# A change to a kernel

A Trainium2 kernel in Tile. Each change is traced through the code before it is run; then its result is given, and at the end why.

## The inputs

From the reference program:

~~~python
D_MODEL = 1024
BATCH = 1
SEQ = 256
DEPTH = 2
HEAD_DIM = 64
Q_BLOCK = 128
ROPE_THETA = 10000.0
EPS = 1e-6
NSA_HEADS = 8
NSA_KV_GROUPS = 2
NSA_CMP_LEN = 32
NSA_CMP_STRIDE = 16
NSA_CMP_HIDDEN = 128
NSA_SEL_LEN = 64
NSA_SEL_TOPK = 16
NSA_WINDOW = 512
FORCE_SCORE = 1e9
NSA_WIDTH = NSA_HEADS * HEAD_DIM
NSA_KV_WIDTH = NSA_KV_GROUPS * HEAD_DIM
FOX_HEADS = 8
FOX_WIDTH = FOX_HEADS * HEAD_DIM
MEM_LEN = 256
MEM_HEADS = 4
MEM_HEAD_DIM = 128
MEM_WIDTH = MEM_HEADS * MEM_HEAD_DIM
N_BRANCH = 3
IN_SPLITS = (NSA_WIDTH, 6 * NSA_KV_WIDTH, 3 * NSA_HEADS, NSA_WIDTH,
             3 * FOX_WIDTH, FOX_HEADS, FOX_WIDTH,
             MEM_WIDTH, MEM_WIDTH,
             N_BRANCH * D_MODEL)
IN_WIDTH = sum(IN_SPLITS)
kernel_name = 'hybrid_nsa_fox_memory_block'
_drawn_inputs = setup_inputs
def setup_inputs(seed: int = 0) -> dict:
    key = jax.random.key(seed)
    ks = jax.random.split(key, 24)
    f32 = jnp.float32
    L = DEPTH
    def nrm(k, shape, scale):
        return jax.random.normal(k, shape, f32) * scale
    def gain(k, shape):
        return 1.0 + 0.05 * jax.random.normal(k, shape, f32)
    cmp_in = NSA_CMP_LEN * HEAD_DIM
    return {
        'x': nrm(ks[0], (BATCH, SEQ, D_MODEL), 1.0),
        'mem': nrm(ks[1], (BATCH, MEM_LEN, D_MODEL), 1.0),
        'norm_g': gain(ks[2], (L, D_MODEL)),
        'mem_norm_g': gain(ks[3], (L, D_MODEL)),
        'w_in': nrm(ks[4], (L, D_MODEL, IN_WIDTH), D_MODEL ** -0.5),
        'nsa_q_norm': gain(ks[5], (L, HEAD_DIM)),
        'nsa_k_norm': gain(ks[6], (L, 3, HEAD_DIM)),
        'cmp_pe_k': nrm(ks[7], (L, NSA_CMP_LEN, HEAD_DIM), 0.1),
        'cmp_w1_k': nrm(ks[8], (L, cmp_in, NSA_CMP_HIDDEN), cmp_in ** -0.5),
        'cmp_w2_k': nrm(ks[9], (L, NSA_CMP_HIDDEN, HEAD_DIM), NSA_CMP_HIDDEN ** -0.5),
        'cmp_pe_v': nrm(ks[10], (L, NSA_CMP_LEN, HEAD_DIM), 0.1),
        'cmp_w1_v': nrm(ks[11], (L, cmp_in, NSA_CMP_HIDDEN), cmp_in ** -0.5),
        'cmp_w2_v': nrm(ks[12], (L, NSA_CMP_HIDDEN, HEAD_DIM), NSA_CMP_HIDDEN ** -0.5),
        'fox_q_norm': gain(ks[13], (L, HEAD_DIM)),
        'fox_k_norm': gain(ks[14], (L, HEAD_DIM)),
        'fox_f_bias': jax.random.uniform(ks[15], (L, FOX_HEADS), f32, 1.0, 4.0),
        'mem_q_norm': gain(ks[16], (L, MEM_HEAD_DIM)),
        'mem_k_norm': gain(ks[17], (L, MEM_HEAD_DIM)),
        'w_mem_kv': nrm(ks[18], (L, D_MODEL, 2 * MEM_WIDTH), D_MODEL ** -0.5),
        'w_branch_a': nrm(ks[19], (L, NSA_WIDTH, D_MODEL), NSA_WIDTH ** -0.5),
        'w_branch_b': nrm(ks[20], (L, FOX_WIDTH, D_MODEL), FOX_WIDTH ** -0.5),
        'w_branch_m': nrm(ks[21], (L, MEM_WIDTH, D_MODEL), MEM_WIDTH ** -0.5),
        'w_out': nrm(ks[22], (L, D_MODEL, D_MODEL), D_MODEL ** -0.5),
    }
def setup_inputs(seed=0):
    import zlib
    import numpy as np
    out = dict(_drawn_inputs(seed))
    spreads = {}
    factors = {'norm_g': 3.022,
     'mem_norm_g': 8.0,
     'nsa_q_norm': 8.0,
     'nsa_k_norm': 8.0,
     'cmp_pe_k': 8.0,
     'cmp_pe_v': 4.378,
     'fox_q_norm': 8.0,
     'fox_k_norm': 8.0,
     'mem_q_norm': 8.0,
     'mem_k_norm': 8.0}
    for name, (base, spread) in spreads.items():
        noise = np.random.default_rng([zlib.crc32(name.encode()), seed]).standard_normal(out[name].shape)
        drawn = base * np.exp(spread * noise) if base else spread * noise
        out[name] = __import__('jax').numpy.asarray(drawn.astype(out[name].dtype))
    for name, factor in factors.items():
        out[name] = (out[name] * factor).astype(out[name].dtype)
    return out
~~~

## The kernel

This version passes the check below. Parts that the changes do not touch are left out, as marked.

~~~python
from contextlib import ExitStack
import numpy as np
import concourse.bass as bass
import concourse.tile as tile
from concourse import mybir
from concourse._compat import with_exitstack
F32 = mybir.dt.float32
F32R = mybir.dt.float32r
AF = mybir.ActivationFunctionType
ALU = mybir.AluOpType
AXX = mybir.AxisListType.X
D = 1024
T = 256
NT = 2
NEG = -1e30
EPS = 1e-6
C_Q, C_K1, C_K2, C_SA = 0, 512, 896, 1304
# ... lines 18 to 24 stand in the diff
    inv = (10000.0 ** (-np.arange(half, dtype=np.float32) / np.float32(half))).astype(np.float32)
    ang = np.arange(T, dtype=np.float32)[:, None] * inv[None, :]
    cos, sin = np.cos(ang).astype(np.float32), np.sin(ang).astype(np.float32)
    cos2 = np.concatenate([cos, cos], 1).reshape(NT, 128, 64).transpose(1, 0, 2)
    sin2 = np.concatenate([-sin, sin], 1).reshape(NT, 128, 64).transpose(1, 0, 2)
    ident = np.eye(128, dtype=np.float32)
    p = np.arange(128)
    ntri = -(p[:, None] <= p[None, :]).astype(np.float32)
    even = (p[:, None] == 2 * np.arange(64)[None, :]).astype(np.float32)
    odd = (p[:, None] == 2 * np.arange(64)[None, :] + 1).astype(np.float32)
    t = np.arange(T).reshape(NT, 128).T
    n = np.arange(15)
    cmask = np.where(16 * n[None, None, :] + 31 <= t[:, :, None], 0.0, NEG).astype(np.float32)
    bmask = 0.5 * (p[:, None] // 16 == np.arange(8)[None, :]).astype(np.float32)
    cm = np.where(p[None, :] <= p[:, None], 0.0, NEG).astype(np.float32)
    parts = [ident, cos2, sin2, ntri, even, odd, cmask, bmask, cm]
    cst = np.concatenate([a.reshape(128, -1) for a in parts], 1).astype(np.float32)
    return np.ascontiguousarray(cst)
def bcast(ap, parts, offset, n):
    return bass.AP(tensor=ap.tensor, offset=ap.offset + offset, ap=[[0, parts], [1, n]])
@with_exitstack
def hybrid_kernel(ctx: ExitStack, tc, I, cst_d, out_d):
    nc = tc.nc
    sb = ctx.enter_context(tc.tile_pool(name="sb", bufs=1))
    ps = ctx.enter_context(tc.tile_pool(name="ps", bufs=1, space=bass.MemoryType.PSUM))
    def S(shape, tag, bufs=1, dt=F32):
        return sb.tile(shape, dt, tag=tag, name=tag, bufs=bufs)
    def bank(tag, bufs):
        return lambda: ps.tile([128, 512], F32, tag=tag, name=tag, bufs=bufs)
    pmm, pS, pT, pO = bank("mm", 3), bank("S", 2), bank("T", 2), bank("O", 1)
    def T2():
        return S([128, 520], "t2", bufs=4)
    def SQ():
        return S([128, 512], "sq")
    def split_rows(w, c0, n):
        k = w.shape[0]
        return [[w[r:r + 256, c0:c0 + n]] for r in range(0, k, 256)]
# ... lines 62 to 68 stand in the diff
            for nm in ORDER:
                if nm == "K2":
                    out += [a + b for a, b in zip(split_rows(w, C_K2, 408), split_rows(w, C_F, 8))]
                elif nm == "SA":
                    out += [a + ["grd"] for a in split_rows(w, C_SA, 512)]
                elif nm == "FK":
                    for a, b in zip(split_rows(w, COL[nm], 512), cw):
                        out += [a, b]
                elif nm == "MG":
                    out += split_rows(w, C_MG, 512) + split_rows(w, C_MG + 512, 512)
                else:
                    out += split_rows(w, COL[nm], 384 if nm == "K1" else 512)
            for i, nm in enumerate("abm"):
                if i:
                    out += split_rows(w, C_MG + i * D, 512) + split_rows(w, C_MG + i * D + 512, 512)
                for n in (0, 512):
                    wb = I[f"w_branch_{nm}"][l]
                    if i == 0:
                        out += [[wb[g * 256 + r:g * 256 + r + 128, n:n + 512] for g in range(2)] for r in (0, 128)]
                    else:
                        out += split_rows(wb, n, 512)
            o0, o1 = split_rows(I["w_out"][l], 0, 512), split_rows(I["w_out"][l], 512, 512)
            out += o0[:2] + o1[:2] + o0[2:] + o1[2:]
            if l == 0:
                out += mkv(1)
        return out
    W = stream()
    loaded, parts = [], []
    RAW, LEAD = 4, 2
    gates = {}
    def gate(dst, src):
        nc.gpsimd.tensor_copy(dst[0:1, 0:1], src[0:1, 0:1])
    def load_w():
        if len(loaded) == len(W):
            return
        spec = [c for c in W[len(loaded)] if c != "grd"]
        raw = S([128, 1024], "wraw", bufs=RAW)
        if len(loaded) in gates:
            gate(raw, gates[len(loaded)])
        if spec[0].shape[0] == 128:
            v, n = raw.rearrange("p (k f) -> p k f", k=2), 512
            for g, c in enumerate(spec):
                nc.sync.dma_start(v[g * 64:(g + 1) * 64], c.rearrange("(k d) f -> d k f", d=64))
            loaded.append((v, n))
            return
        if spec[0].shape[0] == 1024:
            v, n = raw.rearrange("p (k f) -> p k f", k=8), 128
        else:
            v, n = raw.rearrange("p (k f) -> p k f", k=2), sum(c.shape[1] for c in spec)
        c0 = 0
        if not loaded:
            for j in range(2):
                nc.sync.dma_start(v[:, j], spec[0][j * 128:(j + 1) * 128])
            spec = []
            n = 512
        for c in spec:
            nc.sync.dma_start(v[:, :, c0:c0 + c.shape[1]], c.rearrange("(k p) f -> p k f", p=128))
            c0 += c.shape[1]
        loaded.append((v, n))
    def split_w():
# ... lines 129 to 132 left out
        wh = S([128, 1024], "whi", bufs=3, dt=F32R).rearrange("p (k f) -> p k f", k=k)
        wl = S([128, 1024], "wlo", bufs=3, dt=F32R).rearrange("p (k f) -> p k f", k=k)
        if "grd" in W[len(parts)]:
# ... lines 136 to 140 left out
            parts.append((wh, wl, n))
            return
        for j in (slice(0, 1), slice(1, 2)) if not parts else (slice(0, k),):
            nc.scalar.activation(wh[:, j, :n], v[:, j, :n], AF.Copy)
            nc.vector.tensor_tensor(wl[:, j, :n], v[:, j, :n], wh[:, j, :n].bitcast(F32), op=ALU.subtract)
        parts.append((wh, wl, n))
    used = [0]
    def next_w():
        q = used[0]
        used[0] += 1
        while len(parts) < min(q + 1 + LEAD, len(W)):
            while len(loaded) < min(len(parts) + RAW, len(W)) and len(loaded) <= len(parts):
                load_w()
# ... lines 154 to 157 left out
    within = []
    done_ = set()
    def later(d, fn):
        conts.append((clock[0] + d, fn))
# ... lines 162 to 166 left out
    def hand_out(left):
        for _ in range(-(-len(small) // left)):
            small.pop(0)()
    def put(*fns):
        def f():
            for fn in fns:
                fn()
        if lump[0]:
            f()
        else:
            small.append(f)
    def put_T(blocks, then):
        q = []
        def one(i, b):
            if i == 0:
                q.append(pT())
            b = b()
            nc.tensor.transpose(q[0][0:b.shape[1], i * 128:(i + 1) * 128], b, ident)
        for i, b in enumerate(blocks):
            put(lambda i=i, b=b: one(i, b), *([lambda: then(q[0])] if i == len(blocks) - 1 else []))
    def tick():
        flush()
        clock[0] += 1
        unit_step()
        due = [c for c in conts if c[0] <= clock[0]]
        conts[:] = [c for c in conts if c[0] > clock[0]]
        for _, fn in due:
            fn()
    def unit_step():
        t_, p_ = pipe
        pipe[1], pipe[0] = t_, None
        if units and done_.issuperset(units[0].deps):
            u_ = units.pop(0)
            u_.scores()
            pipe[0] = u_
        if p_:
            p_.product()
        if t_:
            t_.transpose()
    def mark(k):
        done_.add(k)
    def need(k):
        for _ in range(60):
            if k in done_:
                flush()
# ... lines 212 to 218 stand in the diff
            ts = slice(t * 128, (t + 1) * 128)
            o_ = pp[t][:, :n]
            for k in range(2):
                kg = g * 2 + k
                for i, (a, w_) in enumerate(((hi, wh), (lo, wh), (hi, wl))):
                    mi = nc.tensor.matmul(o_, a[:, kg, ts], w_[:, k, :n], start=(kg == 0 and i == 0),
                                          stop=(last and k == 1 and i == 2))
                    if small:
                        with tc.issue_after(mi.ins):
# ... lines 228 to 234 stand in the diff
    def gemm(act, kk, consume, between=None, bank=None):
        bank = bank or pmm
        pp = [bank(), bank()]
        for g in range(kk // 2):
            gemm_steps(act, pp, g, g == kk // 2 - 1, consume)
            if between:
                between(g)
    cst = S([128, cst_d.shape[1]], "cst")
    mrow0 = S([128, NT, D], "big")
    def mem_cols(mrow, g):
        cs = slice(g * 256, (g + 1) * 256)
        nc.sync.dma_start(mrow[:, :, cs], I["mem"][0].rearrange("(t p) d -> p t d", p=128)[:, :, cs])
    grow = [S([16, 128], "tm", bufs=2) for i in range(2)]
    for i, nm in enumerate(("mem_norm_g", "norm_g")):
        nc.scalar.dma_start(grow[i], I[nm].rearrange("l (k p) -> (l k) p", p=128))
    nc.gpsimd.memset(cst[:, 0:128], 1.0)
# ... lines 251 to 272 stand in the diff
    def take(n):
        off[0] += n
        return cst[:, off[0] - n:off[0]]
    ident = take(128)
    cos = take(128).rearrange("p (t d) -> p t d", t=2)
    sin = take(128).rearrange("p (t d) -> p t d", t=2)
    ntri = take(128)
    sel = [take(64), take(64)]
    cmask = take(30).rearrange("p (t n) -> p t n", t=2)
    bmask = take(8)
    cm = take(128)
    mhalf = S([128, 16], "mhalf")
    nc.gpsimd.memset(mhalf, -0.5)
    nones = ntri[:, 127:128].to_broadcast([128, 128])
    x = [S([128, D], f"x{t}") for t in range(NT)]
    gk = S([128, 32], "gk")
    def gain_cols(i):
        gp = pT()
        nc.tensor.transpose(gp[:, 0:16], grow[i], ident[0:16, 0:16])
        nc.vector.tensor_copy(gk[:, i * 16:i * 16 + 16], gp[:, 0:16])
    gain_cols(0)
    evq = [0]
    def evac(dst, src):
        evq[0] += 1
        if evq[0] % 2:
            nc.scalar.activation(dst, src, AF.Copy)
        else:
            nc.vector.tensor_copy(dst, src)
    def b3(ap, nh, w):
        return ap[:, :, None].to_broadcast([ap.shape[0], nh, w])
    def heads(p, n):
        return p.rearrange("p (h d) -> p h d", h=n)
    def rstd_of(ss, width, tag, scale=1.0):
        n = ss.shape[1]
        r = S([128, n], tag, bufs=4)
# ... lines 308 to 312 left out
    def ss_heads(src, nh, w, scale=1.0):
        sq = SQ()[:, :nh * w]
        ss = S([128, 8], "ss", bufs=6)[:, :nh]
        if nh <= 4:
            for h in range(nh):
                k = slice(h * w, (h + 1) * w)
# ... lines 319 to 329 left out
    def act_pair(kk, tag):
        return [S([128, kk * T], tag + hl, bufs=2, dt=F32R).rearrange("p (k t) -> p k t", k=kk) for hl in "hl"]
    def to_T(dst, src, t, k0, scale=1.0):
        hi, lo = dst[:2]
        ts = slice(t * 128, (t + 1) * 128)
        put_T([lambda k=k: src[:, k * 128:(k + 1) * 128] for k in range(4)],
              lambda q: split_evac(hi[:, k0:k0 + 4, ts], lo[:, k0:k0 + 4, ts], q.rearrange("p (k t) -> p k t", k=4), scale))
    ev = []
    def to_T_scaled(dst, src, g, gain, then=lambda: None):
        hi, lo = dst[:2]
        def out(q):
            for k in range(2):
                kg, s = g * 2 + k, q[:, k * 256:(k + 1) * 256]
                gc = gain[:, kg:kg + 1]
                ev[:] = [nc.scalar.activation(hi[:, kg, :], s, AF.Copy, scale=gc)]
                nc.vector.scalar_tensor_tensor(lo[:, kg, :], s, gc, hi[:, kg, :].bitcast(F32), op0=ALU.mult,
                                               op1=ALU.subtract)
            then()
        put_T([lambda k=k, t=t: src(t)[:, (g * 2 + k) * 128:(g * 2 + k + 1) * 128] for k in range(2) for t in range(NT)], out)
    def rope(dst, src, nh, Ct, St, eng=None):
        tmp = heads(T2()[:, :nh * 64], nh)
        nc.vector.tensor_tensor(dst, src, Ct, op=ALU.mult)
        nc.vector.tensor_tensor(tmp[:, :, 0:32], src[:, :, 32:64], St[:, :, 0:32], op=ALU.mult)
        nc.vector.tensor_tensor(tmp[:, :, 32:64], src[:, :, 0:32], St[:, :, 32:64], op=ALU.mult)
        (eng or nc.gpsimd).tensor_tensor(dst, dst, tmp, op=ALU.add)
    def tb(ap, nh):
        return ap[:, None, :].to_broadcast([128, nh, 64])
    def mem_load():
        mrow = S([128, NT, D], "big")
        for g in range(4):
            mem_cols(mrow, g)
        return mrow
    def mem_norm(l, mrow):
        mT = act_pair(8, "aT")
        for g in range(4):
            def f(g=g):
                to_T_scaled(mT, lambda t: mrow[:, t, :], g, gk[:, l * 8:l * 8 + 8],
                            lambda: mark("mem") if g == (3 if l else 0) else None)
# ... lines 368 to 377 stand in the diff
        with tc.issue_after(ev[0].ins):
            for t in range(NT):
                ss = S([128, 1], "ssx", bufs=4)
                nc.scalar.activation(S([128, D], "t4", bufs=2), mrow[:, t, :], AF.Square, accum_out=ss)
                res.append(rstd_of(ss, D, "rm"))
    def mem_kv(l, mT, rm):
        KT = [S([128, 4, T], f"mK{i}", dt=F32R) for i in range(2)]
        V = [S([128, NT, 512], f"mV{i}", dt=F32R) for i in range(2)]
        def on_k(t, p):
            ss = ss_heads(p, 4, 128, scale=rm[t])
            r = rstd_of(ss, 128, "rmk", rm[t])
            def s1():
                kn = T2()[:, :512]
                nc.vector.tensor_tensor(heads(kn, 4), heads(p, 4), b3(r, 4, 128), op=ALU.mult)
                def s2():
                    ts = slice(t * 128, (t + 1) * 128)
                    put_T([lambda h=h: kn[:, h * 128:(h + 1) * 128] for h in range(4)],
                          lambda q: split_evac(KT[0][:, :, ts], KT[1][:, :, ts], q.rearrange("p (h t) -> p h t", h=4)))
                later(1 + t, s2)
            later(1, s1)
# ... lines 398 to 405 stand in the diff
            self.left, self.done, self.O = n, done, None
        def add(self, cols, lhsT, rhs):
            def f():
                first = self.O is None
                if first:
                    self.O = pO()
                nc.tensor.matmul(self.O[0:lhsT.shape[1], cols], lhsT, rhs, start=first, stop=False,
                                 skip_group_check=True)
            put(f)
        def close(self):
            self.left -= 1
            if self.left == 0:
                add = small.pop()
                put(add, lambda: self.done(self.O))
    class Unit:
        fox = False
        def __init__(self, deps, score, groups, diag, gate, order, product):
            self.deps = deps
            self.score, self.groups, self.diag, self.gate, self.order, self.prod = score, groups, diag, gate, order, product
        def scores(self):
            box = []
            def bank():
                if not box:
                    box.append(pS())
                return box[0]
            self.score(bank)
            mm = small.pop()
            put(mm, lambda: self.softmax(box[0]))
        def softmax(self, sp):
            if self.diag:
                v = self.diag(sp)
                c_ = [128, v.shape[1], 128]
                nc.vector.tensor_tensor(v, v, cm[:, None, :].to_broadcast(c_), op=ALU.add)
            m = S([128, 4], "m", bufs=4)
            d = S([128, 4], "d", bufs=4)
            self.P = S([128, 512], "P", bufs=2)
            n = 0
            for o_, w, c in self.groups:
                nc.vector.tensor_reduce(m[:, n:n + c], heads(sp[:, o_:o_ + w * c], c), axis=AXX, op=ALU.max, negate=True)
                for i in range(c):
                    k = slice(o_ + i * w, o_ + (i + 1) * w)
                    nc.scalar.activation(self.P[:, k], sp[:, k], AF.Exp, bias=m[:, n:n + 1], accum_out=d[:, n:n + 1])
                    n += 1
            d = d[:, :n]
            nc.vector.reciprocal(d, d)
            if self.gate is not None:
                g = self.gate()
                dg = d if len(g.shape) == 2 else heads(d, g.shape[1])
                nc.vector.tensor_tensor(dg, dg, g, op=ALU.mult)
            n = 0
            for o_, w, c in self.groups:
                P3 = heads(self.P[:, o_:o_ + w * c], c)
                nc.gpsimd.tensor_tensor(P3, P3, b3(d[:, n:n + c], c, w), op=ALU.mult)
                n += c
        def transpose(self):
            w = 128 * len(self.order)
            def out(q):
                self.PT = [S([128, 512], tag, bufs=2, dt=F32R)[:, :w] for tag in ("PTh", "PTl")]
                split_evac(self.PT[0], self.PT[1], q[:, :w])
            put_T([lambda b=b: self.P[:, b * 128:(b + 1) * 128] for b in self.order], out)
        def product(self):
            self.prod(*self.PT)
    def fold(dst, O, rows, cols=slice(0, 512)):
        tm = S([128, 512], "tm", bufs=2)[0:64, :cols.stop - cols.start]
        nc.scalar.activation(tm, O[64:128, cols], AF.Copy)
        nc.vector.tensor_tensor(dst[rows], O[0:64, cols], tm, op=ALU.add)
    kc2 = S([128, 2, 2, 16], "kcT", dt=F32R)
    nc.gpsimd.memset(kc2.bitcast(F32), 0.0)
    kcT = [kc2[:, :, i, :] for i in range(2)]
# ... lines 475 to 493 stand in the diff
                nc.sync.dma_start(cst[:, 128:], cst_d[:, 128:])
            nc.sync.dma_start(sm[:, 0:64], bcast(I["nsa_q_norm"], 128, l * 64, 64))
# ... lines 496 to 514 stand in the diff
        Ct = S([128, NT, 3, 64], "Ct")
        St = S([128, NT, 3, 64], "St")
        def tables():
            nc.gpsimd.tensor_tensor(fg, gcol[:, 0:1], gcol[:, 1:2], op=ALU.mult)
            nc.gpsimd.tensor_scalar(fg, fg, 0.125, None, op0=ALU.mult)
            nc.gpsimd.tensor_tensor(mg, gcol[:, 2:3], gcol[:, 3:4], op=ALU.mult)
            nc.gpsimd.tensor_scalar(mg, mg, 128.0 ** -0.5, None, op0=ALU.mult)
            for i, a in enumerate((0, 2, 3)):
                gv = g4[:, a, :]
                for t in range(NT):
# ... lines 525 to 531 stand in the diff
            for t in range(NT):
                ss = S([128, 1], "ssx", bufs=4)
                with tc.issue_after(ev[0].ins):
                    nc.scalar.activation(xn[t], x[t], AF.Square, accum_out=ss)
                r = rstd_of(ss, D, "rx")
                later(1 if l == 0 else 1 + t,
                      lambda t=t, r=r: nc.vector.tensor_scalar(xn[t], x[t], r, None, op0=ALU.mult))
            for g in range(4):
                later((1 if l == 0 else 3) + g, lambda g=g: to_T_scaled(hT, lambda t: xn[t], g, gk[:, 16 + l * 8:24 + l * 8]))
            later(4 if l == 0 else 6, lambda: mark(("h", l)))
        later(4 if l == 0 else 1, norm_x)
        need("mem")
        mKT, mV = mem_kv(l, mT, rm)
        done_.discard("mem")
        need(("h", l))
        lump[0] = False
        KH = S([128, 2, 2, T], "KH", dt=F32R)
        kcr = S([128, 512], "Vc").rearrange("p (t i g d) -> p t i g d", t=2, i=2, g=2)
        gat = S([128, NT, 8, 3], "gat")
        fz = S([128, NT, 8], "fz")
        def rope_k(t, p, i):
            r = rstd_of(ss_heads(p, 2, 64), 64, "rk")
            kr = heads(T2()[:, :128], 2)
            rope(kr, heads(p, 2), 2, tb(Ct[:, t, i, :], 2), tb(St[:, t, i, :], 2), nc.vector)
            def s1():
                nc.vector.tensor_tensor(kr, kr, b3(r, 2, 64), op=ALU.mult)
                def out(q):
                    ts = slice(t * 128, (t + 1) * 128)
                    for g in range(2):
                        gs, os_ = slice(g * 64, (g + 1) * 64), slice(64 - g * 64, 128 - g * 64)
                        nc.scalar.activation(KH[gs, g, i - 1, ts], q[gs, 0:128], AF.Copy)
                        nc.scalar.activation(KH[os_, g, i - 1, ts], q[gs, 0:128], AF.Copy)
                        nc.vector.tensor_tensor(KL[gs, g, i - 1, ts], q[gs, 0:128], KH[gs, g, i - 1, ts].bitcast(F32),
# ... lines 565 to 568 left out
                later(2 + t, s2)
            later(1, s1)
# ... lines 571 to 585 left out
        def run_k1():
            gemm(hT, 8, on_k1, bank=pS)
            later(5, lambda: compress_in(0))
            later(6, lambda: compress_in(1))
        Lhl = [S([128, 1024], tag, bufs=2, dt=F32R)[:, :960].rearrange("p (c n) -> p c n", c=16)
               for tag in ("oTh", "oTl")]
        def compress_in(i):
            q = []
            todo = [(g, t, a) for g in range(2) for t in range(NT) for a in range(2)]
            def one(g, t, a):
                if not q:
                    q.append(pT())
                nc.tensor.matmul(q[0][a * 64:(a + 1) * 64, g * 128 + t * 64:g * 128 + (t + 1) * 64],
                                 kcr[:, t, i, g, :], sel[a], start=True, stop=True)
            for j, gta in enumerate(todo):
                put(lambda gta=gta: one(*gta), *([lambda: compress_rows(i, q[0])] if j == len(todo) - 1 else []))
        def compress_rows(i, q):
            L = T2()[:, :480].rearrange("p (c g n) -> p c g n", c=16, g=2)
            for g in range(2):
                src = q[:, g * 128:(g + 1) * 128].rearrange("p (n c) -> p c n", c=8)
                for c8 in range(2):
                    cs = slice(c8 * 8, (c8 + 1) * 8)
# ... lines 608 to 613 left out
            later(1, s1)
        def run_k2():
            gemm(hT, 8, on_k2)
            later(1, forget)
        ncs = S([8, T], "ncs")
        def forget():
# ... lines 620 to 637 left out
            later(1, s1)
            def s2():
                cp = pT()
# ... lines 641 to 646 left out
            later(2, s2)
        QA = S([128, 2, 4, T], "big", dt=F32R)
        def on_q(t, p):
# ... lines 650 to 652 left out
            def s1():
# ... lines 654 to 657 left out
                def out(q):
                    q = q.rearrange("p (j t) -> p j t", j=4)
                    ts = slice(t * 128, (t + 1) * 128)
                    for g in range(2):
                        gs, os_ = slice(g * 64, (g + 1) * 64), slice(64 - g * 64, 128 - g * 64)
# ... lines 663 to 666 left out
                later(1 + t, lambda: put_T([lambda j=j: qp[:, j].rearrange("p g d -> p (g d)") for j in range(4)], out))
            later(1, s1)
        def run_q():
            gemm(hT, 8, on_q)
        def on_silu(dst):
            def f(_, p):
                th = SQ()[:, :512]
                nc.scalar.activation(th, p, AF.Tanh, scale=0.5)
                nc.vector.scalar_tensor_tensor(dst(_), th, 1.0, p, op0=ALU.add, op1=ALU.mult)
            return f
        def silu_path_T():
            sg = S([128, 4, T], "sg", bufs=2)
            hi, lo = hT
            pp = [pmm(), pmm()]
            for q in range(4):
                wh, wl, _ = next_w()
                for j in range(4):
                    o_ = pp[j // 2][:, (j % 2) * 256:(j % 2 + 1) * 256]
                    for k in range(2):
                        kg = q * 2 + k
                        ch, cl = [w_[:, k, j * 128:(j + 1) * 128] for w_ in (wh, wl)]
                        for i, (w_, a) in enumerate(((ch, hi), (ch, lo), (cl, hi))):
# ... lines 689 to 693 left out
                    if q == 3 and j % 2:
                        on_silu(lambda i: sg[:, 2 * i:2 * i + 2, :].rearrange("p j t -> p (j t)"))(j // 2, pp[j // 2])
# ... lines 696 to 698 left out
        def run_s(nm):
            sg_[nm] = silu_path_T()
            mark((nm, l))
        Vc = S([128, 512], "Vc").rearrange("p (r g d) -> p r g d", r=4, g=2)
        def compress_out(i, hp):
            ch = S([60, 128], "cmph")
            nc.scalar.activation(ch, hp[0:60, 0:128], AF.Copy)
            def s1():
                q = pT()
                nc.tensor.transpose(q[:, 0:60], ch, ident[0:60, 0:60])
                hs = S([128, 30], "cmphs", bufs=2)
                nc.vector.tensor_reduce(hs, q[:, 0:60].rearrange("p (a n) -> p n a", a=2), axis=AXX, op=ALU.add)
                th = S([128, 30], "cmpth", bufs=2)
                nc.scalar.activation(th, hs, AF.Tanh, scale=0.5)
                def s2():
                    if i == 0:
                        sT = S([128, 30], "sT")
                        nc.vector.scalar_tensor_tensor(sT, th, 1.0, hs, op0=ALU.add, op1=ALU.mult)
                        later(1, lambda: key(sT))
                    else:
# ... lines 719 to 722 left out
                        later(1, lambda: value(sT))
                later(1, s2)
            def key(sT):
                kp = pT()
# ... lines 727 to 733 left out
                def s4():
# ... lines 735 to 737 left out
                    def s5():
                        q2 = pT()
                        nc.tensor.transpose(q2[:, 0:30], kn.rearrange("p g d -> p (g d)"), ident[0:30, 0:30])
                        nc.scalar.activation(kcT[0][:, :, 0:15], heads(q2[:, 0:30], 2), AF.Copy)
                        for g in range(2):
                            gs = slice(g * 64, (g + 1) * 64)
# ... lines 744 to 746 left out
                    later(1, s5)
                later(1, s4)
            def value(sT):
                vp = pT()
# ... lines 751 to 754 left out
            later(1, s1)
        cbox = []
        def compress_step(j):
            i, half = divmod(j, 2)
            if half == 0:
                need(("L", l, i))
                cbox[:] = [pS()]
            hp = cbox[0]
            wh, wl, _ = next_w()
# ... lines 764 to 771 left out
        class Cmp:
# ... lines 773 to 776 left out
            def scores(self):
                box, ts = [], slice(self.t * 128, (self.t + 1) * 128)
                def one(g, r):
                    if not box:
                        box.append(pS()[:, 0:256].rearrange("p (h a n) -> p h a n", a=2, n=16))
# ... lines 782 to 807 left out
            def transpose(self):
                def out(q):
                    self.eT = S([128, 128], "eT")
                    evac(self.eT, q[:, 0:128])
                put_T([lambda: self.e.rearrange("p h n -> p (h n)")], out)
            def product(self):
                box = []
                def one(r):
                    if not box:
                        box.append(pO())
# ... lines 818 to 822 left out
        def nsa_units(t):
            ts = slice(t * 128, (t + 1) * 128)
            sw = S([128, 512], "o", bufs=2)
# ... lines 826 to 833 left out
            for g in range(2):
                gs = slice(g * 64, (g + 1) * 64)
                out = Out(2 if t == 0 else 4, lambda O, gs=gs: fold(sw, O, gs))
                for br in ((None,) if t == 0 else (0, 1)):
                    for r0 in (0, 2):
                        def score(sp, br=br, g=g, r0=r0, gs=gs):
# ... lines 840 to 843 left out
                            for j in range(2):
                                for k_ in (kh, kl):
                                    put(lambda j=j, k_=k_: nc.tensor.matmul(
                                        sp()[:, j * 256:(j + 1) * 256], QA[:, g, r0 + j, ts], k_,
                                        start=(j == 0 and k_ is kh), stop=(j == 1 and k_ is kl), skip_group_check=True))
                        def product(ph, pl, br=br, g=g, r0=r0, out=out):
                            cols = slice(r0 * 128, (r0 + 2) * 128)
                            for b in range(2):
                                v = VN[:, b, 0, g] if br is None else VN[:, br, b, g]
                                out.add(cols, v, ph[:, b * 256:(b + 1) * 256])
                                out.add(cols, v[:, 0:64], pl[:, b * 256:(b + 1) * 256])
# ... lines 855 to 861 left out
                        res.append(Unit(deps, score, *args, (0, 2, 1, 3), product))
            res.append(Cmp(t, done_c))
            return res
        fqT, fkT = [S([128, 8, T], n, bufs=2)[0:65] for n in ("aTh", "aTl")]
# ... lines 866 to 870 left out
        def on_fqk(dst, is_q):
            def f(t, p):
                r = rstd_of(ss_heads(p, 8, 64), 64, "rf")
                def s1():
                    z = T2()[:, :512]
                    nc.vector.tensor_tensor(heads(z, 8), heads(p, 8), b3(r, 8, 64), op=ALU.mult)
                    def out(q):
                        for e in range(2):
                            d = dst[0:64, e::2, t * 128:(t + 1) * 128]
                            es = slice(e * 64, (e + 1) * 64)
                            s = q[es].rearrange("p (j t) -> p j t", j=4)
                            if is_q:
                                nc.scalar.activation(d, s, AF.Copy, scale=fg[es])
                            else:
                                evac(d, s)
                        for h0 in (0, 4):
                            mark(("q" if is_q else "k", l, t, h0))
                    later(1 + t, lambda: put_T([lambda j=j: z[:, j * 128:(j + 1) * 128] for j in range(4)], out))
                later(1, s1)
            return f
        def merge_gate():
            th = [S([128, NT, 512], "t4", bufs=2) for n in range(2)]
            for n in range(2):
                gemm(hT, 8, lambda t, p: nc.scalar.activation(th[n][:, t], p, AF.Tanh, scale=0.5))
# ... lines 895 to 897 left out
        def branch(i, act, th, key):
            need(("oT" + key, l, 0))
            need(("oT" + key, l, 1))
            for n in range(2):
                def f(t, p, n=n):
                    uv, tn = u[:, t, n * 512:(n + 1) * 512], th[n][:, t]
                    if i == 0:
                        nc.vector.scalar_tensor_tensor(uv, tn, 1.0, p, op0=ALU.add, op1=ALU.mult)
                    else:
                        nc.vector.scalar_tensor_tensor(tn, tn, 1.0, p, op0=ALU.add, op1=ALU.mult)
                        nc.gpsimd.tensor_tensor(uv, uv, tn, op=ALU.add)
                    if i == 2:
                        later(2 if n == 0 else 1, lambda: to_T(uT, uv, t, n * 4, 0.5))
                gemm(act, 4, f)
        ob_ = act_pair(4, "oT")
        def fox_units():
            res = []
            for h0 in range(0, 8, 2):
                def done(O, h0=h0):
                    pr = S([128, 256], "pr")
                    for j in range(2):
                        fold(pr, O, slice(j * 64, (j + 1) * 64), slice(j * 256, (j + 1) * 256))
# ... lines 920 to 925 left out
                for h in (h0, h0 + 1):
# ... lines 927 to 931 left out
                    def product(ph, pl, h=h, out=out):
                        c = (h % 2) * 256
                        for kb in range(2):
                            cols, ks = slice(c + kb * 128, c + 256), slice(kb * 256, 256 + kb * 128)
                            out.add(cols, fV[:, kb, h, :], ph[:, ks])
                            out.add(cols, fV[:, kb, h, 0:64], pl[:, ks])
                        out.close()
                    res.append(Unit([(n_, l, t, h0 // 4 * 4) for n_ in "qk" for t in range(NT)] + [("fv", l), ("SB", l)], score, [(0, 128, 1), (128, 256, 1)],
# ... lines 940 to 943 left out
        def on_mq(t, p):
            r = rstd_of(ss_heads(p, 4, 128), 128, "rmk")
            def s1():
                z = T2()[:, :512]
                nc.vector.tensor_tensor(heads(z, 4), heads(p, 4), b3(r, 4, 128), op=ALU.mult)
                def out(q):
                    ts = slice(t * 128, (t + 1) * 128)
                    split_evac(mq[0][:, :, ts], mq[1][:, :, ts], q.rearrange("p (h t) -> p h t", h=4), mg)
                    mark(("mq", l, t))
                later(1 + t, lambda: put_T([lambda h=h: z[:, h * 128:(h + 1) * 128] for h in range(4)], out))
            later(1, s1)
        def run_mq():
            while any(u_.fox for u_ in units):
                tick()
            mq_ = S([128, 2, 4, T], "aTh", bufs=2, dt=F32R)
            mq[:] = [mq_[:, i] for i in range(2)]
            gemm(hT, 8, on_mq)
        om_ = act_pair(4, "oT")
        def mem_units():
            res = []
            for h0 in (0, 2):
# ... lines 965 to 971 left out
                for j in range(2):
                    h = h0 + j
                    def score(bank_, h=h):
                        for t in range(NT):
                            ts = slice(t * 128, (t + 1) * 128)
                            for i_, (a, b) in enumerate(((0, 0), (1, 0), (0, 1))):
# ... lines 978 to 980 left out
                    def product(ph, pl, h=h, j=j, out=out):
                        cols = slice(j * 256, (j + 1) * 256)
                        for b in range(2):
                            vh, vl = [v[:, b, h * 128:(h + 1) * 128] for v in mV]
                            bs = slice(b * 256, (b + 1) * 256)
                            out.add(cols, vh, ph[:, bs])
                            out.add(cols, vh, pl[:, bs])
                            out.add(cols, vl, ph[:, bs])
                        out.close()
                    res.append(Unit([("mq", l, 0), ("mq", l, 1), ("SM", l)], score, [(0, 256, 2)], None, None, (0, 2, 1, 3), product))
# ... lines 991 to 998 left out
        runs = dict(K1=run_k1, K2=run_k2, Q=run_q, MQ=run_mq,
                    FK=lambda: gemm(hT, 8, on_fqk(fkT, False), between=compress_step),
                    FQ=lambda: gemm(hT, 8, on_fqk(fqT, True)),
                    FV=lambda: (gemm(hT, 8, on_fv), mark(("fv", l))))
        for nm in ORDER:
            if nm == "MG":
                th = merge_gate()
            elif nm in runs:
                runs[nm]()
            else:
                run_s(nm)
# ... lines 1010 to 1015 left out
        pp = [[(pS if n else pmm)() for t in range(NT)] for n in range(2)]
        def on_out(n):
            def f(t, p):
                ns = slice(n * 512, (n + 1) * 512)
                nc.vector.tensor_tensor(x[t][:, ns], p, x[t][:, ns], op=ALU.add)
                if l == 1:
                    nc.sync.dma_start(out_d[0, t * 128:(t + 1) * 128, ns], x[t][:, ns])
            return f
        for n, g in ((0, 0), (0, 1), (1, 0), (1, 1), (0, 2), (0, 3), (1, 2), (1, 3)):
            gemm_steps(uT, pp[n], g, g == 3, on_out(n))
            if l == 0 and (n, g) == (1, 1):
                mrow = mem_load()
                box = []
                later(1, lambda: box.append(mem_norm(1, mrow)))
        if l == 0:
            mT = box[0]
    while conts or units or pipe[0] or pipe[1]:
        tick()
_INS = ['x', 'mem', 'norm_g', 'mem_norm_g', 'w_in', 'nsa_q_norm', 'nsa_k_norm',
        'cmp_pe_k', 'cmp_w1_k', 'cmp_w2_k', 'cmp_pe_v', 'cmp_w1_v', 'cmp_w2_v',
        'fox_q_norm', 'fox_k_norm', 'fox_f_bias', 'mem_q_norm', 'mem_k_norm', 'w_mem_kv',
# ... lines 1037 to 1052 left out
~~~

## The check

Each version is built for the chip and then run in the instruction-level simulator with its race detector on. The run must end, and the outputs must be finite and agree with the reference within bounds. A version can fail by a data race, a semaphore race, a deadlock, NaN or inf, wrong values, a read of memory that it has not written, or a refusal by the build. The simulator fills memory that was never written with NaN and refuses most reads of bytes that still belong to an earlier tile. Tile gives a tile its slot at its first write; tiles of one tag take their slots in the order in which the code first writes them, while other ready work may be reordered; a deadlock over slots is found when the kernel is built.

## Change 1, to the kernel above

~~~diff
--- before.py
+++ after.py
@@ -18,7 +18,7 @@
 C_FQ, C_FK, C_FV, C_F, C_SB = 1816, 2328, 2840, 3352, 3360
 C_MQ, C_SM, C_MG = 3872, 4384, 4896
 COL = dict(K1=C_K1, Q=C_Q, FQ=C_FQ, FK=C_FK, FV=C_FV, SB=C_SB, SM=C_SM, MQ=C_MQ)
-WARM = 4
+WARM = 5
 ORDER = "K2 K1 Q SA SB FK MG FQ FV SM MQ".split()
 def shape_constants():
     half = 32
@@ -62,7 +62,8 @@
     def stream():
         def mkv(l):
             return split_rows(I["w_mem_kv"][l], 0, 512) + split_rows(I["w_mem_kv"][l], 512, 512)
-        out = mkv(0)
+        k_, v_ = mkv(0)[:4], mkv(0)[4:]
+        out = [w for kv in zip(k_, v_) for w in kv]
         for l in range(2):
             w = I["w_in"][l]
             cw = [[I[f"cmp_w1_{nm}"][l][r:r + 1024, :]] for nm in ("k", "v") for r in (0, 1024)]
@@ -212,7 +213,7 @@
                 return
             tick()
         raise AssertionError(k)
-    def gemm_steps(act, pp, g, last, consume):
+    def gemm_steps(act, pp, g, last, consume, pinned=False):
         hi, lo = act[:2]
         wh, wl, n = next_w()
         for t in range(NT):
@@ -228,7 +229,7 @@
                             hand_out(12 - t * 6 - k * 3 - i)
             if last:
                 consume(t, o_)
-            if t == 0 and within:
+            if t == 0 and within and pinned:
                 with tc.issue_after(mi.ins):
                     within.pop(0)()
         tick()
@@ -251,22 +252,21 @@
     nc.gpsimd.affine_select(out=cst[:, 0:128], in_=cst[:, 0:128], pattern=[[-1, 128]], compare_op=ALU.is_equal,
                             fill=0.0, base=0, channel_multiplier=1)
     landed = lambda i: loaded[i][0].rearrange("p k f -> p (k f)")
-    gates[1] = mrow0[:, 0, 0:256]
     mem_cols(mrow0, 0)
     load_w()
+    gates[1] = mrow0[:, 0, 0:256]
+    load_w()
+    gate(mrow0[:, 0, 256:], landed(0)[:, 512:])
     mem_cols(mrow0, 1)
     load_w()
-    gate(mrow0[:, 0, 512:], mrow0[:, 0, 256:512])
-    gates[2] = mrow0[:, 0, 256:512]
+    gates[3] = landed(1)
+    load_w()
+    gate(mrow0[:, 0, 512:], landed(1))
     mem_cols(mrow0, 2)
-    load_w()
-    gate(mrow0[:, 0, 768:], landed(1))
-    gates[3] = landed(2)
-    mem_cols(mrow0, 3)
     zero = S([128, 512], "P", bufs=2, dt=F32R)
     nc.vector.memset(zero.bitcast(F32), 0.0)
     nc.scalar.activation(S([128, 1], "ssx", bufs=4), zero.bitcast(F32)[:, 0:1], AF.Copy)
-    zp = pS()
+    zp = pO()
     for _ in range(WARM):
         nc.tensor.matmul(zp, zero[:, 0:128], zero, start=True, stop=True)
     off = [0]
@@ -368,10 +368,10 @@
             if l:
                 later(1 + g, f)
             elif g:
-                within.append(f if g < 3 else lambda f=f: (f(), gain_cols(1), mem_stats(mrow, rm)))
+                within.append({1: f, 2: lambda f=f: (f(), gain_cols(1)), 3: lambda f=f: (f(), mem_stats(mrow, rm))}[g])
             else:
                 f()
-                for _ in range(2):
+                for _ in range(3):
                     tc.keep_in_program_order(nc.tensor.matmul(zp, zero[:, 0:128], zero, start=True, stop=True))
         return mT
     def mem_stats(mrow, res):
@@ -398,8 +398,14 @@
         def on_v(t, p):
             nc.scalar.activation(V[0][:, t], p, AF.Copy, scale=rm[t])
             nc.vector.scalar_tensor_tensor(V[1][:, t], p, rm[t], V[0][:, t].bitcast(F32), op0=ALU.mult, op1=ALU.subtract)
-        gemm(mT, 8, on_k)
-        gemm(mT, 8, on_v)
+        if l:
+            gemm(mT, 8, on_k)
+            gemm(mT, 8, on_v)
+            return KT, V
+        kb, vb = [pS(), pS()], [pmm(), pmm()]
+        for g in range(4):
+            gemm_steps(mT, kb, g, g == 3, on_k)
+            gemm_steps(mT, vb, g, g == 3, on_v, pinned=True)
         return KT, V
     class Out:
         def __init__(self, n, done):
@@ -475,19 +481,20 @@
     KL = S([128, 2, 2, T], "KL", dt=F32R)
     for g in range(2):
         nc.gpsimd.memset(KL[(1 - g) * 64:(2 - g) * 64, g].bitcast(F32), 0.0)
+    cols = S([128, 72], "cols")
     mT = mem_norm(0, mrow0)
     rm = []
+    gate(mrow0[:, 0, 768:], landed(2))
+    mem_cols(mrow0, 3)
     for t in range(NT):
-        gate(x[t], landed(2))
+        gate(x[t], landed(3))
         nc.sync.dma_start(x[t], I["x"][0, t * 128:(t + 1) * 128, :])
     for l in range(2):
         sm = S([128, 264], "smallp")
         g4 = sm[:, 0:256].rearrange("p (a d) -> p a d", a=4)
         fbias = sm[:, 256:264]
-        gcol = S([128, 4], "gcol")
-        nc.gpsimd.memset(gcol, 1.0)
-        col = lambda name: I[name][l:l + 1, :].rearrange("a p -> p a")
-        pe = S([128, 2, 16], "pe")
+        pe = cols[:, l * 36:l * 36 + 32].rearrange("p (i c) -> p i c", i=2)
+        gcol = cols[:, l * 36 + 32:l * 36 + 36]
         w2 = S([128, 2, 64], "w2")
         def small0():
             if l == 0:
@@ -496,19 +503,27 @@
             nc.sync.dma_start(sm[:, 64:256], bcast(I["nsa_k_norm"], 128, l * 192, 192))
             nc.sync.dma_start(fbias, bcast(I["fox_f_bias"], 128, l * 8, 8))
         def small1():
-            for e in range(2):
-                es = slice(e * 64, (e + 1) * 64)
-                nc.sync.dma_start(gcol[es, 0:1], col("fox_q_norm"))
-                nc.sync.dma_start(gcol[es, 1:2], col("fox_k_norm"))
-            nc.sync.dma_start(gcol[:, 2:3], col("mem_q_norm"))
-            nc.sync.dma_start(gcol[:, 3:4], col("mem_k_norm"))
+            rows = S([128, 128], "tm", bufs=2)[0:72]
+            for i in range(2):
+                for j, nm in enumerate(("k", "v")):
+                    nc.sync.dma_start(rows[i * 36 + j * 16:i * 36 + j * 16 + 16],
+                                      I[f"cmp_pe_{nm}"][i].rearrange("(c a) d -> c (a d)", a=2))
+                for j, nm in enumerate(("fox_q_norm", "fox_k_norm", "mem_q_norm", "mem_k_norm")):
+                    r_ = rows[i * 36 + 32 + j:i * 36 + 33 + j]
+                    for e in range(2 if j < 2 else 1):
+                        nc.sync.dma_start(r_[:, e * 64:e * 64 + 64] if j < 2 else r_, I[nm][i:i + 1, :])
+            def turn():
+                q = pT()
+                nc.tensor.transpose(q[:, 0:72], rows, ident[0:72, 0:72])
+                nc.vector.tensor_copy(cols, q[:, 0:72])
+            later(2, turn)
         def small2():
             for i, nm in enumerate(("k", "v")):
-                nc.sync.dma_start(pe[:, i, :], I[f"cmp_pe_{nm}"][l].rearrange("(c a) d -> (a d) c", a=2))
                 nc.sync.dma_start(w2[:, i, :], I[f"cmp_w2_{nm}"][l])
-        d0 = 3 if l == 0 else 0
+        d0 = 5 if l == 0 else 0
         later(d0, small0)
-        later(d0 + 1, small1)
+        if l == 0:
+            later(d0 + 1, small1)
         later(d0 + 2, small2)
         fg = S([128, 1], "fg")
         mg = S([128, 1], "mg")
@@ -525,7 +540,7 @@
                     nc.gpsimd.tensor_tensor(Ct[:, t, i, :], cos[:, t, :], gv, op=ALU.mult)
                     nc.gpsimd.tensor_tensor(St[:, t, i, 0:32], sin[:, t, 0:32], gv[:, 32:64], op=ALU.mult)
                     nc.gpsimd.tensor_tensor(St[:, t, i, 32:64], sin[:, t, 32:64], gv[:, 0:32], op=ALU.mult)
-        later(d0 + 2, tables)
+        later(d0 + (4 if l == 0 else 2), tables)
         hT = act_pair(8, "aT")
         def norm_x():
             xn = [S([128, D], "t4", bufs=2) for t in range(NT)]
~~~

### Trace

1. The hunks in order.
- `WARM` goes from 4 to 5: one more dummy matmul.
- `stream`: the first eight weight chunks become k0, v0, k1, v1 and so on, for layer 0 only.
- `gemm_steps` gets `pinned`; `within` is popped only where it is true.
- Preamble: four `load_w()` instead of three, new gates over `mrow0` and `wraw` (4 slots); `zp` moves from tag S (2 banks) to tag O (1 bank).
- `mem_norm`: `gain_cols(1)` moves from the g=3 closure to g=2; three dummy matmuls instead of two.
- `mem_kv`: at l=0, K accumulates in two S banks and V in two mm banks, interleaved.
- New `cols` [128,72]; `mem_cols(mrow0, 3)` moves after `mem_norm`; `x` is gated on `landed(3)`.
- `gcol` and `pe` become views of `cols`; `small1` loads 72 rows (tag tm) and transposes them through a T bank; `d0` is 5, and `tables` runs at `d0 + 4`.

2. Stream against consumption. `split_rows` on 1024 rows gives 4 chunks, so `mkv(0)` has 8 and `zip(k_, v_)` gives k0 v0 … k3 v3. The new loop calls `gemm_steps(mT, kb, g, …)` and then `gemm_steps(mT, vb, g, …)`, each with one `next_w()`: k0, v0, …, k3, v3. `mkv(1)` stays in block order, and `if l:` keeps the two plain gemms for it. These match. The first chunk still goes through `if not loaded`, with n = 512.

3. Gates by hand. w0 loads ungated. `gates[1] = mrow0[:, 0, 0:256]` copies element 0, which `mem_cols(mrow0, 0)` wrote. `landed(0)[:, 512:]` reads raw0[0,512], written by the j=1 DMA since v is k=2, f=512. w2 is ungated; w3 is gated by `landed(1)`; chunk 2 of mem by `landed(1)`, chunk 3 by `landed(2)`, x by `landed(3)`. Four loads fill exactly RAW=4 slots, so none needs a release yet, and all `landed` reads are traced before the first `next_w`.
Every gate points back to an earlier transfer: mem0→w1, w0→mem1, w1→w3 and mem2, w2→mem3, w3→x. There is no ring. Each gated cell is overwritten by the DMA that follows it, a write-after-write that Tile tracks. All copies are SBUF to SBUF on GpSimd, which the Trainium skill's GPSIMD page permits.

4. Loader after four early loads. With q=0 the loop runs while `len(parts) < 3`; `len(loaded) <= len(parts)` is 4<=0, false. At q=2, parts reaches 4 and load 4 takes raw0, whose split is already traced. The body's tail is left out, but the printed conditions do not run short.

5. PSUM. The tags are mm 3, S 2, T 2, O 1: eight banks. Would `zp` in S block `kb = [pS(), pS()]`? It is now `zp = pO()`. Its last write is the third matmul in `mem_norm(0)`, nothing reads it, and the first real `pO()` is in `Out.add` or `Cmp`, much later. K and V lie in different banks, so a `start` on one cannot clear the other's written bits; the Trainium skill's PSUM page limits that clear to the bank of the output. K2's gemm afterwards takes the third mm bank and one released by `on_v`.

6. Which mT chunk is ready? f0 runs in `mem_norm`. The V steps g=0,1,2 pop f1, f2, f3 at t==0, and g=3 finds `within` empty. K1 reads chunk 1 after V0 wrote it; K2 after V1; K3 after V2. Chunk 3 of `mrow0` is traced before f3. `rm` is filled in V2, and `on_k` first indexes `rm[t]` in K3.

7. Ticks at l=0: K0→1, V0→2, K1→3, V1→4, K2→5, V2→6, K3→7, V3→8. `need("mem")` does not tick, because f0 already marked it with lumped puts. `norm_x` is `later(4…)` and so fires after V1. Its `gk[:, 16:24]` is written by `gain_cols(1)`, now in f2 during V1, and is read at tick 5. Had it stayed in f3, chunk 0 would have read unwritten columns; the moved call closes that.

8. Tag t4 (2 slots) has a new order. Formerly `mem_stats` ran in K2 at step 3, before `norm_x`. Now `xn[0]` and `xn[1]` take both slots at tick 4, and the two Square tiles of `mem_stats` come in step 6. They must wait until xn is released, and its last readers are the transposes of `to_T_scaled` g=3, traced at tick 8. `on_k` (step 7) and `on_v` (step 8) need `rm`. Is this a slot cycle?

9. What the g=3 transposes need. xn needs x and rstd "rx", with no `rm`. For T banks, the tag order is f3 in V2 for mem and hT g0 at tick 5, then g1, g2, g3. The `on_k` transposes come from `s1` at tick 7 and `s2` registered for ticks 8 and 9. At tick 8 the due list keeps registration order: hT g3 (registered at tick 4), `turn` (tick 6), `s2` (tick 7). So the T bank of g3 precedes any bank that waits for `rm`.
The evacuations write hT in the second slot of aTh/aTl. Tag ssx has 4: the dummy, two for x, two for mem, so the fifth waits only for the dummy. hT's matmul-free chain waits for neither K nor V evacuation.

10. Engine order for the same question. On ScalarE, hT evacuations of later chunks are traced after the waiting Squares, but ready work may be reordered and the only forced edge is `tc.issue_after(ev[0].ins)`, which puts the Squares after f3's own evacuation, not hT's behind the Squares. The edges around `within.pop(0)()` bind TensorE instructions only. The K3/V3 matmuls do not read `rm`. Hence Squares wait for the hT transposes, then `rm`, then `on_k`/`on_v`: a delay, without a ring.

11. `small1` layout. Per layer there are 36 rows: k at 0–15, v at 16–31, then four norms. `"(c a) d -> c (a d)"` gives [16,128], so after the transpose column c holds a*64+d, the old `"(a d) c"`. Fox rows are written in two 64-wide halves, mem rows whole: 72 x 128, all cells written, so the removed `memset(gcol, 1.0)` leaves nothing uncovered. Tag tm is shared with `grow`; rows takes the slot of `grow[0]`, read by `gain_cols(0)`.
The transpose is [72,128] with `ident[0:72, 0:72]`, output [128,72] in one bank, copied by VectorE, a legal PSUM reader.

12. Readers of `cols`. `small1` is at tick 6, `turn` at 8, `tables` at 9, after the write in program order. `on_k2` consumes in the last K2 step, before tick 12, so Ct and St are there. `small0` at tick 5 loads g4 and the constants before `tables`. `pe` is read in `compress_rows`, after K1. The lines that read it are left out, but the view keeps [128,2,16]. For l=1, `cols[:, 36:72]` is already filled and never rewritten. The `cols` names in `product` and `fold` are locals and cannot rebind the tile that `turn` closes over.

13. Space: `cols` is 288 bytes against 144 removed; rows fits in the tm slot of 2048 bytes. No total is taken here.

14. Weighing. The riskiest access is the Square of `mem_stats` into t4 behind xn; the tick-8 due order, with hT g3's bank ahead of `s2`, closes it. Next is `gk` for layer norms, closed by `gain_cols(1)` in the g=2 closure. No fault remains in the printed lines, so the forecast is that the version passes; the residue is the builder's handling of the t4 wait.

Verdict before the run: it passes the check (chance of passing: 84 in 100).

### Result

The version passed the check.

## Why change 1 passed

A near version read memory that it had not written, or went out of bounds:

~~~text
RuntimeError: Attempt to read data for sbuf tensor gk_99 (id: 19) accessed memory that's uninitialized
~~~

From that version to this one:

~~~diff
--- before.py
+++ after.py
@@ -369,5 +369,5 @@
                 later(1 + g, f)
             elif g:
-                within.append(f if g < 3 else lambda f=f: (f(), gain_cols(1), mem_stats(mrow, rm)))
+                within.append({1: f, 2: lambda f=f: (f(), gain_cols(1)), 3: lambda f=f: (f(), mem_stats(mrow, rm))}[g])
             else:
                 f()
~~~

The place most likely to break is the layer-norm gain. `norm_x` still fires at tick 4, but with K and V interleaved tick 4 now ends V1, where before it ended K3. It queues `to_T_scaled(hT, …, gk[:, 16 + l * 8:24 + l * 8])` for g=0 at tick 5, which ends K2. Columns 16 to 31 of `gk` are written only by `gain_cols(1)`.

The `within` closures run only in V steps, one each: f1 in V0, f2 in V1, f3 in V2. V2 comes after tick 5. The near version kept `gain_cols(1)` in f3, so the read preceded any write, and its message names `gk_99` as uninitialized. This version's `2: lambda f=f: (f(), gain_cols(1))` writes in V1, ahead of the read.

In the kernel before the change all three closures ran in K0, K1 and K2, so `gain_cols(1)` in f3 still came before tick 4. The deciding rule, that a version can fail by a read of memory that it has not written, comes from the check and the message; here it asks that these columns of `gk` be written earlier in program order than their read.

The other large risk is tag `t4`: the Squares of `mem_stats` now queue behind `xn`. The last `xn` transposes are traced at tick 8 before `s2`, so they do not depend on `rm`, and the build accepted this.

On a chip. No chip run of this version is shown, and a pass in the simulator leaves that open.

The trace in hindsight. Step 7 decided it, naming tick 5, `gain_cols(1)` in f2, and the unwritten columns that f3 would leave, which is what the near version's message reports. Two side statements are false. Step 4, "At q=2, parts reaches 4": `q + 1 + LEAD` makes 4 at q=1, and at q=2 the target is 5, when load 4 happens. Step 9 lists the T banks as "f3 in V2 for mem and hT g0 at tick 5": g0 at tick 5 comes first, then f3, then g1 at tick 6. Neither alters the finding. The result settles the `t4` doubt of steps 8 to 10 for the build. Step 4's loop tail and step 12's reading of `pe` rested partly on left-out lines.

To carry over. When interleaving two GEMMs stretches a clocked schedule, recount at which tick each fixed-delay reader fires and in which step each side closure now runs, and check that every first write still precedes its read.
